# A change to a kernel

A Trainium2 kernel in Tile for eight cores. Each change is traced through the code before it is run; then its result is given, and at the end why.

## The inputs

From the reference program:

~~~python
D_MODEL = 1024
BATCH = 1
SEQ = 512
DEPTH = 2
MEM_LEN = 256
RET_HEADS = 4
RET_DK = 64
RET_DV = 128
RET_CHUNK = 256
MOBA_HEADS = 4
MOBA_DH = 64
MOBA_BLOCK = 256
MOBA_TOPK = 3
MOBA_QCHUNK = 32
MEM_HEADS = 4
MEM_DH = 64
N_GROUPS = 4
EXPERTS_PER_GROUP = 4
N_EXPERTS = N_GROUPS * EXPERTS_PER_GROUP
TOPK_IN_GROUP = 2
EXPERT_FF = 512
EPS = 1e-6
PAD_MULT = 256
RET_QK = RET_HEADS * RET_DK
RET_V = RET_HEADS * RET_DV
MOBA_W = MOBA_HEADS * MOBA_DH
MEM_W = MEM_HEADS * MEM_DH
D_MIX = RET_V + MOBA_W + MEM_W
IN_SPLITS = [RET_QK, RET_QK, RET_V, RET_V, MOBA_W, MOBA_W, MOBA_W, MEM_W]
D_IN = sum(IN_SPLITS)
SPLIT_POINTS = [int(v) for v in np.cumsum(IN_SPLITS)[:-1]]
kernel_name = "hymba_retention_moba_memory_hmoe"
_drawn_inputs = setup_float32
def setup_float32(seed: int = 0) -> dict:
    key = jax.random.key(0)
    ks = jax.random.split(key, 24)
    f32 = jnp.float32
    def nrm(k, shape, fan_in):
        return jax.random.normal(k, shape, f32) * (fan_in ** -0.5)
    def gain(k, shape):
        return 1.0 + 0.02 * jax.random.normal(k, shape, f32)
    return {
        "x": jax.random.normal(ks[0], (BATCH, SEQ, D_MODEL), f32),
        "mem": jax.random.normal(ks[1], (BATCH, MEM_LEN, D_MODEL), f32),
        "norm1_g": gain(ks[2], (DEPTH, D_MODEL)),
        "w_in": nrm(ks[3], (DEPTH, D_MODEL, D_IN), D_MODEL),
        "ret_norm_g": gain(ks[4], (DEPTH, RET_HEADS, RET_DV)),
        "moba_qn_g": gain(ks[5], (DEPTH, MOBA_DH)),
        "moba_kn_g": gain(ks[6], (DEPTH, MOBA_DH)),
        "mem_norm_g": gain(ks[7], (DEPTH, D_MODEL)),
        "w_mem_kv": nrm(ks[8], (DEPTH, D_MODEL, 2 * MEM_W), D_MODEL),
        "mem_qn_g": gain(ks[9], (DEPTH, MEM_DH)),
        "mem_kn_g": gain(ks[10], (DEPTH, MEM_DH)),
        "w_out": nrm(ks[11], (DEPTH, D_MIX, D_MODEL), D_MIX),
        "norm2_g": gain(ks[12], (DEPTH, D_MODEL)),
        "w_router_grp": nrm(ks[13], (DEPTH, D_MODEL, N_GROUPS), D_MODEL),
        "b_router_grp": 0.01 * jax.random.normal(ks[14], (DEPTH, N_GROUPS), f32),
        "w_router_exp": nrm(ks[15], (DEPTH, D_MODEL, N_EXPERTS), D_MODEL),
        "b_router_exp": 0.01 * jax.random.normal(ks[16], (DEPTH, N_EXPERTS), f32),
        "w_exp_gate": nrm(ks[17], (DEPTH, N_EXPERTS, D_MODEL, EXPERT_FF), D_MODEL),
        "w_exp_up": nrm(ks[18], (DEPTH, N_EXPERTS, D_MODEL, EXPERT_FF), D_MODEL),
        "w_exp_down": nrm(ks[19], (DEPTH, N_EXPERTS, EXPERT_FF, D_MODEL), EXPERT_FF),
    }
def setup_float32(seed=0):
    import zlib
    import numpy as np
    out = dict(_drawn_inputs(seed))
    spreads = {}
    factors = {'moba_qn_g': 4.79,
     'moba_kn_g': 4.806,
     'mem_norm_g': 5.296,
     'mem_qn_g': 7.809,
     'mem_kn_g': 8.0,
     'b_router_exp': 3.018,
     'ret_norm_g': 2.91}
    for name, (base, spread) in spreads.items():
        noise = np.random.default_rng([zlib.crc32(name.encode()), seed]).standard_normal(out[name].shape)
        drawn = base * np.exp(spread * noise) if base else spread * noise
        out[name] = __import__('jax').numpy.asarray(drawn.astype(out[name].dtype))
    for name, factor in factors.items():
        out[name] = (out[name] * factor).astype(out[name].dtype)
    return out
def setup_inputs():
    return {k: jnp.asarray(v).astype(jnp.bfloat16) for k, v in setup_float32(0).items()}
~~~

## The kernel

This version passes the check below. Parts that the changes do not touch are left out, as marked.

~~~python
import numpy as np
import ml_dtypes
import concourse.bass as bass
from concourse import mybir
BF = mybir.dt.bfloat16
F16 = mybir.dt.float16
F32 = mybir.dt.float32
I32 = mybir.dt.int32
A = mybir.AluOpType
AF = mybir.ActivationFunctionType
AX = mybir.AxisListType
G8 = [list(range(8))]
EPS = 1e-6
C = 96
ROUNDS = -(-512 // C)
def input_shard_spec():
    ex = (None, ("core_a", "core_b", "hbm"), None, None)
    return {
        "w_out": (None, None, "hbm"),
        "w_router_grp": (None, "hbm", None),
        "w_router_exp": (None, "hbm", None),
        "w_exp_gate": ex,
        "w_exp_up": ex,
        "w_exp_down": ex,
    }
# ... lines 26 to 53 left out
def kernel(tc, ins, outs):
    nc = tc.nc
    V, S, T, P, SY = nc.vector, nc.scalar, nc.tensor, nc.gpsimd, nc.sync
# ... lines 57 to 70 left out
    def ps(dt=F32):
        if over[0]:
            return pd.tile([128, 512 if dt == F32 else 1024], dt, tag="pd", name="pdt")
        return pp.tile([128, 512 if dt == F32 else 1024], dt, tag="ps", name="pst")
    TAGS = {"hT0": "bigA", "hT1": "bigA", "xa0": "bigA", "xa1": "bigA", "fa": "bigA", "yx0": "bigA", "yx1": "bigA",
# ... lines 76 to 78 left out
            "xgT0": "xgT", "xgT1": "xgT", "ksq": "m3", "kn": "m10",
            "sqj": "sqj", "sqj2": "m13", "PT": "m8", "hth0": "m12", "hth1": "m13", "tg": "m7",
            "Pm": "m2"}
    BUFS = {"bigA": 2, "xres": 2}
    def sb(shape, dt, name, pool=None, **k):
        if pool is None and name in TAGS:
            k["tag"] = TAGS[name]
            if k["tag"] in BUFS and BUFS[k["tag"]] > 1:
                k["bufs"] = BUFS[k["tag"]]
        return (pool or ap_).tile(shape, dt, name=name, **k)
    def dep(later, earlier, sync=True):
        tc.add_manual_dep(later.ins, earlier.ins.name,
                          mybir.DependencyInfo(mybir.DependencyClass.Sync if sync else mybir.DependencyClass.NoSync,
                                               mybir.DependencyReason.DATA), reason="order")
    cid = sb([128, 128], BF, "cid", cp)
    S.dma_start(out=cid[:], in_=dr["cb"][:, 0, :])
    vrow = sb([8, 128], BF, "vrow", cp)
    S.dma_start(out=vrow[:], in_=ins["norm1_g"][0].rearrange("(k p) -> k p", p=128))
# ... lines 97 to 101 left out
    S.dma_start(out=vrow3[:], in_=ins["mem_norm_g"][:, :].rearrange("l (k p) -> (l k) p", p=128))
# ... lines 103 to 118 left out
    COLS = ((0, 64, hd * 64 + q4 * 1536), (64, 64, hd * 64 + q4 * 1536 + 256),
            (128, 64, hd * 128 + q4 * 1792 - hq * 64 + 512), (192, 64, hd * 128 + q4 * 1472 - hq * 64 + 576),
            (256, 128, hd * 128 + 1024))
    def load_win(l, part=range(5), gate=None):
        wv = ins["w_in"][l].rearrange("(k p) n -> p k n", p=128)
        for a in part:
            c0, n, off = COLS[a]
            off = nc.s_assert_within(SY.snap(off), 0, 2560 - n, skip_runtime_bounds_check_because="pid < 8 bounds every column offset")
            d = SY.dma_start(out=wi[l][:, :, c0:c0 + n], in_=wv[:, :, bass.ds(off, n)])
            if gate is not None:
                dep(d, gate)
    load_win(0, range(4))
    wm = [sb([128, 8, 128], BF, f"wm{l}", wp) for l in range(2)]
    def load_wm(l):
        v = ins["w_mem_kv"][l].rearrange("(k p) n -> p k n", p=128)
        SY.dma_start(out=wm[l][:, :, 0:64], in_=v[:, :, bass.ds(hd * 64, 64)])
        SY.dma_start(out=wm[l][:, :, 64:128], in_=v[:, :, bass.ds(hd * 64 + 256, 64)])
# ... lines 136 to 160 left out
    def load_wout(l, gate=None):
        w = ins["w_out"][l]
        for d in (SY.dma_start(out=wo[l][:, 0:4, :], in_=w[0:512, :].rearrange("(k p) n -> p k n", p=128)),
                  SY.dma_start(out=wo[l][0:64, 4:8, :], in_=w[512:768, :].rearrange("(k p) n -> p k n", p=64)),
                  SY.dma_start(out=wo[l][64:128, 4:8, :], in_=w[768:1024, :].rearrange("(k p) n -> p k n", p=64))):
            if gate is not None:
                dep(d, gate)
    def load_moe(l, part, gate=None, half=None):
        e, kind = part
        t, n = {"g": (wg, "w_exp_gate"), "u": (wu, "w_exp_up"), "d": (wd, "w_exp_down")}[kind]
        ks = slice(0, t[l].shape[2]) if half is None else slice(4 * half, 4 * half + 4)
        d = SY.dma_start(out=t[l][:, e, ks], in_=ins[n][l, e].rearrange("(k p) n -> p k n", p=128)[:, ks])
        if gate is not None:
            dep(d, gate)
    load_wout(0)
    def load_router(l):
        SY.dma_start(out=wr[l][:, :, 0:4], in_=ins["w_router_grp"][l].rearrange("(k p) n -> p k n", p=128))
        SY.dma_start(out=wr[l][:, :, 4:20], in_=ins["w_router_exp"][l].rearrange("(k p) n -> p k n", p=128))
        SY.dma_start(out=bb[l][:, 0:4], in_=ins["b_router_grp"][l:l + 1, :].to_broadcast([128, 4]))
        SY.dma_start(out=bb[l][:, 4:20], in_=ins["b_router_exp"][l:l + 1, :].to_broadcast([128, 16]))
# ... lines 181 to 196 left out
    def warm(n, lhs=None, p=None):
        p = ps() if p is None else p
        m = None
        for _ in range(n):
            m = T.matmul(p[:], lhsT=(ones_16[:] if lhs is None else lhs), rhs=wrm[:], start=True, stop=True)
        return m
# ... lines 203 to 212 left out
    def rcol_from(ss, n, name):
        sd = sb([128, n], F32, name + "_sd")
        S.activation(sd[:], ss, AF.Sqrt, bias=eps[:], scale=1.0 / 1024)
        r = sb([128, n], F32, name)
        V.reciprocal(r[:], sd[:])
        return r
    def newton_steps(out, t, a, iters):
        r = [lambda: V.tensor_scalar(out=a.bitcast(I32), in0=t.bitcast(I32), scalar1=1, scalar2=None, op0=A.arith_shift_right),
             lambda: V.tensor_scalar(out=out.bitcast(I32), in0=a.bitcast(I32), scalar1=-1, scalar2=0x5F3759DF, op0=A.mult, op1=A.add)]
        for _ in range(iters):
            r += [lambda: V.tensor_tensor(out=a, in0=out, in1=out, op=A.mult),
                  lambda: V.scalar_tensor_tensor(out=a, in0=a, scalar=-0.5, in1=t, op0=A.mult, op1=A.mult),
                  lambda: V.scalar_tensor_tensor(out=out, in0=a, scalar=1.5, in1=out, op0=A.add, op1=A.mult)]
        return r
    def newton(out, t, a, iters):
        for f in newton_steps(out, t, a, iters):
            f()
    def weave(*lists):
        lists = [list(x) for x in lists]
        while any(lists):
            for x in lists:
                if x:
                    x.pop(0)()
    hT0 = sb([128, 4, 2, 4, 128], F16, "hT0")
    ss0 = sb([128, 4], F32, "ss0")
    sqj = sb([128, 1024], BF, "sqj")
    sqj2 = sb([128, 1024], BF, "sqj2")
    S.activation(sqj[:], x_sb[:, 0, :], AF.Square, accum_out=ss0[:, 0:1])
    for c in range(2):
        for k2 in range(4):
# ... lines 243 to 247 left out
            for a in range(2):
# ... lines 249 to 253 left out
                else:
                    eva = S.activation(dst, src, AF.Copy, scale=vec[:, k:k + 1])
        if c == 0:
            warm(3)
    sq3 = V.tensor_tensor_reduce(out=sqj2[:], in0=x_sb[:, 3, :], in1=x_sb[:, 3, :], scale=1.0, scalar=0.0,
                                 op0=A.mult, op1=A.add, accum_out=ss0[:, 3:4])
    dep(sq3, evl, False)
    for i in (1, 2):
        sqa = S.activation(sqj[:], x_sb[:, i, :], AF.Square, accum_out=ss0[:, i:i + 1])
        dep(sqa, eva, False)
    rc0 = sb([128, 4], F32, "rc0")
# ... lines 265 to 269 left out
    def eps0():
        V.tensor_scalar(out=ev0[:], in0=ss0[:], scalar1=EPS / 1024, scalar2=EPS * EPS, op0=A.mult, op1=A.add)
# ... lines 272 to 278 left out
    V.tensor_scalar(out=vec2[:, 16:18], in0=vec2[:, 16:18], scalar1=0.5, scalar2=None, op0=A.mult)
# ... lines 280 to 297 left out
        def rest():
            (P if l else V).tensor_tensor(out=whi[:, :, 64:128], in0=wm[l][:, :, 64:128], in1=gb, op=A.mult)
# ... lines 300 to 316 left out
    def mem_sq_v(junk):
        V.tensor_tensor_reduce(out=junk, in0=mem_sb[:, 0, :], in1=mem_sb[:, 0, :], scale=1.0, scalar=0.0, op0=A.mult, op1=A.add,
                               accum_out=ssm[:, 0:1])
    def mem_sq():
        S.activation(sqj[:], mem_sb[:, 1, :], AF.Square, accum_out=ssm[:, 1:2])
        nt = sb([128, 2], F32, "nwt2")
        na = sb([128, 2], F32, "nwa2")
        return [lambda: V.tensor_scalar(out=nt[:], in0=ssm[:], scalar1=1.0 / 1024, scalar2=EPS, op0=A.mult, op1=A.add),
                lambda: V.tensor_scalar(out=evm[:], in0=nt[:], scalar1=EPS, scalar2=None, op0=A.mult)
                ] + newton_steps(rcm[:], nt[:], na[:], 2)
    def mem_kv_mm(l):
        pk = ps()
        for i in range(2):
            for k in range(8):
                mt = memT[:, k, i * 128:(i + 1) * 128]
                T.matmul(pk[:, i * 128:(i + 1) * 128], lhsT=mt, rhs=whl[l][:, k, 0:128], start=(k == 0), stop=False)
                T.matmul(pk[:, i * 128:i * 128 + 64], lhsT=mt, rhs=whl[l][:, k, 128:192], start=False, stop=(k == 7))
        return pk[:, 0:256].rearrange("p (i c) -> p i c", i=2)
    def mem_kv_fin(l, pkv, kvs=None):
# ... lines 336 to 343 left out
        for i in range(2):
            S.activation(ksq[:, i, :], pkv[:, i, 0:64], AF.Square, accum_out=sk[:, i:i + 1])
        if kvs is not None:
            S.copy(kvs[:], pkv)
            pkv = kvs
        P.memset(vm[:, :, 64:66], 1.0)
        def vals_():
            for i in range(2):
                S.activation(vm[:, i, 0:64], pkv[:, i, 64:128], AF.Copy, scale=rcm[:, i:i + 1])
        ch = [lambda: V.scalar_tensor_tensor(out=gkm[:, l, :], in0=gkb[:, l, 0, :], scalar=0.125, in1=gkb[:, l, 1, :], op0=A.mult, op1=A.mult),
              lambda: V.scalar_tensor_tensor(out=nt[:], in0=sk[:], scalar=1.0 / 64, in1=evm[:], op0=A.mult, op1=A.add)]
        ch += newton_steps(rk[:], nt[:], na[:], 2)
        def mul(dst, i):
            return lambda: V.scalar_tensor_tensor(out=dst[:, i], in0=pkv[:, i, 0:64], scalar=rk[:, i:i + 1], in1=gkm[:, l, :],
                                                  op0=A.mult, op1=A.mult)
# ... lines 359 to 362 left out
    def mem_kT(hl2, act=None):
        pt = ps(F16)
        for i in range(2):
            T.transpose(pt[:, i * 128:(i + 1) * 128], hl2[:, i].rearrange("p a b -> p (a b)"), ident16)
        kt = sb([128, 256], F16, "kT2", tag="kT2")
        (V.tensor_copy if act is None else S.copy)(kt[:], pt[:, 0:256])
        return kt
    kvs = sb([128, 2, 128], F32, "kvs", cp)
    x_own = xo_bf
    def hk(hT, k):
        return hT[:, :, k // 4, k % 4, :]
    def hl(hT, k, i):
        return hT[:, i, k // 4, k % 4, :]
    KA, KB = (0, 1, 4, 5), (2, 3, 6, 7)
    def dup(y, lo, hi):
        return y[lo:hi, :, 0, :], y[lo:hi, :, 1, :]
    def f4(a):
        return a.rearrange("p (j t) -> p j t", j=4)
    def bc3(r, n):
        return r.unsqueeze(2).to_broadcast([r.shape[0], r.shape[1], n])
    def finish(yt, y, gain):
        for h in range(2):
# ... lines 385 to 394 left out
            else:
                S.activation(d, src, AF.Copy, scale=1.0 if gain is None else gain)
    def mix_ret(l, hT, rc, y):
        w = wi[l]
# ... lines 399 to 404 left out
        V.tensor_scalar(out=rh[:], in0=rc[:], scalar1=0.5, scalar2=None, op0=A.mult)
        r2 = sb([128, 4], F32, "rsq", tag="rsq")
        V.tensor_tensor(out=r2[:], in0=rc[:], in1=rc[:], op=A.mult)
        pqk = ps()
        def vg(c0, ks=range(8), p=None):
            if p is None:
                p = pd.tile([128, 512], F32, tag="pd", name="pdt")
            for i in range(4):
                for k in ks:
                    T.matmul(p[:, i * 128:(i + 1) * 128], lhsT=hl(hT, k, i), rhs=w[:, k, c0:c0 + 128], start=(k == 0 and i == 0),
                             stop=(k == 7 and i == 3))
            return p
        def qk(ks):
            for k in ks:
                T.matmul(pqk[:], lhsT=w[:, k, 0:128], rhs=hk(hT, k), start=(k == 0), stop=(k == 7))
# ... lines 420 to 439 left out
        V.tensor_tensor(out=m1[:], in0=qkr[:], in1=rot[:, 0, :], op=A.mult)
        m2 = sb([128, 512], F16, "m2t", tag="m3")
        V.tensor_tensor(out=m2[:], in0=prt[:], in1=rot[:, 1, :], op=A.mult)
        V.tensor_tensor(out=kT[:], in0=m1[64:128, :], in1=m2[64:128, :], op=A.add)
        V.tensor_tensor(out=qT[:], in0=m1[0:64, :], in1=m2[0:64, :], op=A.add)
        for g in range(4):
            S.activation(v[:, g, :], pvv[:, g * 128:(g + 1) * 128], AF.Copy, scale=rc[:, g:g + 1])
        pgg = vg(256)
        for g in range(4):
            S.activation(th[:, g, :], pgg[:, g * 128:(g + 1) * 128], AF.Tanh, scale=rh[:, g:g + 1])
        pt = sb([128, 4, 512], F16, "ptd", tag="m7")
        for kb in range(4):
# ... lines 452 to 458 left out
        for i in range(4):
            for kb in range(i + 1):
                T.matmul(po[:, i * 128:(i + 1) * 128], lhsT=pt[:, kb, (i - kb) * 128:(i - kb + 1) * 128], rhs=v[:, kb, :],
                         start=(kb == 0), stop=(kb == i))
            S.activation(osq[:], po[:, i * 128:(i + 1) * 128], AF.Square, accum_out=so[:, i:i + 1])
        V.scalar_tensor_tensor(out=sg[:], in0=th[:], scalar=1.0, in1=f4(pgg[:]), op0=A.add, op1=A.mult)
        t1 = sb([128, 4, 128], F32, "t1", tag="m13")
        t1_ = V.tensor_tensor(out=t1[:], in0=f4(po[:]), in1=sg[:], op=A.mult)
        V.tensor_tensor(out=so[:], in0=so[:], in1=r2[:], op=A.mult)
# ... lines 468 to 471 left out
        sd = sb([128, 4], F32, "sd", tag="sd")
        S.activation(sd[:], so[:], AF.Sqrt, bias=eps[:], scale=1.0 / 128)
        V.reciprocal(sd[:], sd[:])
        V.tensor_tensor(out=sd[:], in0=sd[:], in1=r2[:], op=A.mult)
# ... lines 476 to 480 left out
    def mix_soft(l, hT, rc, ev, y):
# ... lines 482 to 505 left out
        def proj(c, ks=range(8)):
            if len(pj) == c:
                p = pd.tile([128, 512], F32, tag="pd", name="pdt")
                pj.append(p[:].rearrange("p (i s) -> p i s", i=2))
            for i in range(2):
                for k in ks:
                    T.matmul(pj[c][:, i, :], lhsT=hl(hT, k, 2 * c + i), rhs=w[:, k, 0:256], start=(k == 0 and i == 0), stop=(k == 7 and i == 1))
        def raw(c):
            cs = slice(2 * c, 2 * c + 2)
            p = pj[c]
            q_ = S.activation(sqs[:, cs, :], p[:, :, 0:192], AF.Square)
            S.copy(nr[:, cs, 0, :], p[:, :, 0:64])
            S.copy(nr[:, cs, 1:3, :], p[:, :, 128:192].unsqueeze(2).to_broadcast([128, 2, 2, 64]))
            return q_
        def norms(c):
            cs = slice(2 * c, 2 * c + 2)
            return [lambda: V.tensor_reduce(out=nt[:, cs, :], in_=sqs[:, cs, :].rearrange("p i (h d) -> p i h d", h=3), axis=AX.X, op=A.add),
                    lambda: V.scalar_tensor_tensor(out=nt[:, cs, :], in0=nt[:, cs, :], scalar=1.0 / 64, in1=bc3(ev[:, cs], 3),
                                                   op0=A.mult, op1=A.add)
                    ] + newton_steps(fac[:, cs, :], nt[:, cs, :], na[:, cs, :], 2) + [
                lambda: V.tensor_tensor(out=nr[:, cs, 3, :], in0=pj[c][:, :, 64:128], in1=bc3(fac[:, cs, 1], 64), op=A.mult)]
        def vals(c):
            for i in range(2):
                g = 2 * c + i
                S.activation(va[:, g, 0:64], pj[c][:, i, 192:256], AF.Copy, scale=rc[:, g:g + 1])
        def qTr(c):
            p1 = ps(F16)
            for i in range(2):
                T.transpose(p1[0:64, i * 128:(i + 1) * 128], nr[:, 2 * c + i, 0, :], ident16)
            S.copy(qT[:, 256 * c:256 * c + 256], p1[0:64, 0:256])
        def cqT(c):
            p1 = ps(F16)
            for i in range(2):
                T.transpose(p1[:, i * 128:(i + 1) * 128], nr[:, 2 * c + i, 1:3, :].rearrange("p a b -> p (a b)"), ident16)
            S.copy(cq[:, 256 * c:256 * c + 256], p1[:, 0:256])
        def kTr(c):
            p1 = pd.tile([128, 1024], F16, tag="pd", name="pdt") if l else ps(F16)
            for i in range(2):
                T.transpose(p1[0:64, i * 128:(i + 1) * 128], nr[:, 2 * c + i, 3, :], ident16)
            S.activation(kT[:, 256 * c:256 * c + 256], p1[0:64, 0:256], AF.Copy, scale=vk[0:64, l:l + 1])
        def mem_mm(h, n=0):
            p = ps()
            warm(n, p=p)
            for a in range(2):
                i = 2 * h + a
                T.matmul(p[:, a * 256:(a + 1) * 256], lhsT=cq[:, i * 128:(i + 1) * 128], rhs=kT2[:], start=True, stop=True)
            rs = slice(2 * h, 2 * h + 2)
            def exps():
                for a in range(2):
                    i = 2 * h + a
                    S.activation(pM[:, 2 * i:2 * i + 2, :].rearrange("p a b -> p (a b)"), p[:, a * 256:(a + 1) * 256], AF.Exp,
                                 bias=nb[:, i, 1:2], scale=fac[:, i, 2:3])
            return [lambda: V.tensor_reduce(out=mx[:, rs, 1], in_=p[:].rearrange("p (a m) -> p a m", a=2), axis=AX.X, op=A.max),
                    lambda: V.scalar_tensor_tensor(out=nb[:, rs, 1], in0=mx[:, rs, 1], scalar=-1.0, in1=fac[:, rs, 2],
                                                   op0=A.mult, op1=A.mult)], exps
        def moba_mm(i, nw=0):
            n = (i + 1) * 128
            b0 = i * (i + 1) // 2
            p = ps()
            warm(nw, p=p)
            T.matmul(p[:, 0:n], lhsT=qT[:, i * 128:n], rhs=kT[:, 0:n], start=True, stop=False)
            T.matmul(p[:, i * 128:n], lhsT=identb, rhs=mS, start=False, stop=True)
            def exps():
                S.activation(pS[:, b0:b0 + i + 1, :].rearrange("p a b -> p (a b)"), p[:, 0:n], AF.Exp, bias=nb[:, i, 0:1],
                             scale=fac[:, i, 0:1])
            return [lambda: V.tensor_reduce(out=mx[:, i, 0:1], in_=p[:, 0:n], axis=AX.X, op=A.max),
                    lambda: V.scalar_tensor_tensor(out=nb[:, i, 0:1], in0=mx[:, i, 0:1], scalar=-1.0, in1=fac[:, i, 0:1],
                                                   op0=A.mult, op1=A.mult)], exps
        def mobaT(lo, hi):
            p = ps(F16)
            for b in range(lo, hi):
                T.transpose(p[:, (b - lo) * 128:(b - lo + 1) * 128], pS[:, b, :], ident16)
            V.tensor_copy(tS[:, lo:hi, :].rearrange("p a b -> p (a b)"), p[:, 0:(hi - lo) * 128])
        def memTr(h):
            p = ps(F16)
            for b in range(4):
                T.transpose(p[:, b * 128:(b + 1) * 128], pM[:, 4 * h + b, :], ident16)
            d = tM[:, 4 * h:4 * h + 4, :].rearrange("p a b -> p (a b)")
            V.tensor_copy(d, p[:, 0:512])
        def mobaPV():
            po = ps()
            for i in range(4):
                for kb in range(i + 1):
                    T.matmul(po[:, i * 66:(i + 1) * 66], lhsT=tS[:, i * (i + 1) // 2 + kb, :], rhs=va[:, kb, :], start=(kb == 0), stop=(kb == i))
            pov = po[:, 0:264].rearrange("p (i s) -> p i s", i=4)
            def scale_():
                V.reciprocal(den[:, :, 0], pov[:, :, 64])
                V.tensor_tensor(out=yt[:, :, 0:64], in0=pov[:, :, 0:64], in1=bc3(den[:, :, 0], 64), op=A.mult)
            return scale_
        def memPV():
            pom = ps()
            for i in range(4):
                for kb in range(2):
                    T.matmul(pom[:, i * 66:(i + 1) * 66], lhsT=tM[:, 2 * i + kb, :], rhs=vm[:, kb, :], start=(kb == 0), stop=(kb == 1))
            pov = pom[:, 0:264].rearrange("p (i s) -> p i s", i=4)
            def scale_():
                V.reciprocal(den[:, :, 1], pov[:, :, 64])
                V.tensor_tensor(out=yt[:, :, 64:128], in0=pov[:, :, 0:64], in1=bc3(den[:, :, 1], 64), op=A.mult)
            return scale_
        if l:
            for c in range(2):
                proj(c, KA)
            proj(0, KB)
        else:
            proj(0)
        raw(0)
        if l:
            proj(1, KB)
            raw(1)
            cqT(0)
            qTr(0)
            warm(2)
            cqT(1)
            qTr(1)
            vals(0)
            vals(1)
            r0, x0 = mem_mm(0)
            r1, x1 = mem_mm(1)
            n0, n1 = norms(0), norms(1)
            weave(n0[0:3])
            weave(n0[3:-1], n1[0:6])
            weave(n0[-1:])
            weave(n1[6:-1], r0)
            weave(n1[-1:], r1)
            warm(2)
            kTr(0)
            x0()
            ra, xa_ = moba_mm(0, 2)
            rb, xb_ = moba_mm(1)
            kTr(1)
            x1()
            r2_, x2 = moba_mm(2)
            r3, x3 = moba_mm(3)
            weave(ra, rb)
            xa_()
            xb_()
            weave(r2_)
            x2()
            weave(r3)
            x3()
            memTr(0)
            memTr(1)
            mobaT(0, 6)
            sc_ = memPV()
            mobaT(6, 10)
            sc_()
            mobaPV()()
            warm(2)
            finish(yt, y, None)
            warm(7)
        else:
            mem_sq_v(pM[:].rearrange("p a b -> p (a b)").bitcast(BF))
            eps0()
            wv = mem_w(0)
            ev_ = mem_T()
            mn = mem_sq()
            n0, n1 = norms(0), norms(1)
            weave(n0[0:1])
            wv()
            weave(ev_)
            proj(1)
            raw(1)
            pkv = mem_kv_mm(0)
            hl2, vm, ch, vm_ = mem_kv_fin(0, pkv, kvs)
            qTr(0)
            cqT(0)
            weave(n0[1:5], rcs[0:4], mn[0:2])
            weave(n0[5:-1], mn[2:6], rcs[4:8])
            weave(n0[-1:], n1[0:1])
            warm(1)
            kTr(0)
            weave(ch[0:5], n1[1:5], mn[6:], rcs[8:])
            qTr(1)
            cqT(1)
            weave(ch[5:10], n1[5:-1])
            vals(0)
            vals(1)
            vm_()
            ra, xa_ = moba_mm(0)
            rb, xb_ = moba_mm(1)
            weave(n1[-1:] + [ra[0], ch[10], ch[11], rb[0], ch[12], ra[1], ch[13], rb[1]])
            warm(3)
            kTr(1)
            r2_, x2 = moba_mm(2)
            r3, x3 = moba_mm(3)
            xa_()
            xb_()
            kT2 = mem_kT(hl2, True)
            r0, x0 = mem_mm(0)
            r1, x1 = mem_mm(1)
            weave(r2_)
            x2()
            weave(r3)
            mem_w(1)()
            x3()
            weave(r0)
            x0()
            weave(r1)
            x1()
            mobaT(0, 6)
            mobaT(6, 10)
            memTr(0)
            sc_ = mobaPV()
            memTr(1)
            sc_()
            warm(2)
            memPV()()
            warm(3)
            finish(yt, y, None)
            warm(5)
    rc, ev, hT = rc0, ev0, hT0
    for l in range(2):
        y = sb([128, 4, 2, 128], F16, f"y{l}")
        with tc.If(pid < 4) as cmp:
            mix_ret(l, hT, rc, y)
        with cmp.Else():
            with tc.manual_schedule(engines={mybir.EngineType.PE, mybir.EngineType.Activation, mybir.EngineType.DVE, mybir.EngineType.Pool}):
                mix_soft(l, hT, rc, ev, y)
        yr = sb([128, 8, 128], F16, f"yr{l}")
        with tc.collective(replica_groups=G8, shared_outs=[yr[:]], sems=1) as cc:
            inc = cc.remote_dma_broadcast_einops(yr[:], y[:].rearrange("p j b t -> p (j b) t"), remote_sem=cc.sems[0],
                                                 rearrange="R p S t -> S p R t")
            if l == 0:
                pv4 = ps(BF)
                T.transpose(pv4[:, 0:24], vrow4[:, :], identb[0:24, 0:24])
                V.tensor_copy(vec4[:], pv4[:, 0:24])
            warm(4 if l else 3)
            cc.wait_inc(cc.sems[0], inc, acquire=[yr[:]])
        yo32 = sb([128, 1024], F32, f"yo{l}", tag="yo")
        P.memset(yo32[:], 0.0)
        yo = yo32[:].bitcast(F16).rearrange("p (k f) -> p k f", k=8)
        xm = sb([128, 512], F32, f"xm{l}")
        xg = sb([128, 512], F16, f"xg{l}")
        xgT = sb([128, 4, 128], F16, f"xgT{l}")
        sq2 = sb([128, 2], F32, f"sq2{l}")
        for h in range(2):
            cs = slice(h * 256, h * 256 + 256)
            po = ps()
            for k in range(8):
                m = T.matmul(po[:, 0:256], lhsT=yr[:, k, :], rhs=wo[l][:, k, cs], start=(k == 0), stop=(k == 7))
                if k == 0 and h == 0:
                    e2 = m
            V.tensor_tensor(out=xg[:, cs], in0=po[:, 0:256], in1=x_own[:, cs], op=A.add)
            V.tensor_tensor(out=xm[:, cs], in0=po[:, 0:256], in1=x_own[:, cs], op=A.add)
            S.activation(sqj[:, 0:256], xm[:, cs], AF.Square, accum_out=sq2[:, h:h + 1])
        if l == 0:
            load_moe(0, (1, "g"), e2, 1)
        else:
            wd[1] = sb([128, 2, 4, 1024], BF, "wd1", wp, tag="wd")
            load_moe(1, (1, "u"), e2, 0)
        st = sb([128, 24], F32, f"st{l}")
        V.memset(st[:, 21:24], 0.0)
        for h in range(2):
            g = 16 + 4 * l + 2 * h
            ptx = ps(F16)
            for kk in range(2):
                if h and kk:
                    ptx = ps(F16)
                T.transpose(ptx[:, kk * 128:(kk + 1) * 128], xg[:, (2 * h + kk) * 128:(2 * h + kk + 1) * 128], ident16)
                if h and kk:
                    V.tensor_scalar(out=xgT[:, 3, :], in0=ptx[:, 128:256], scalar1=vec4[:, g + 1:g + 2], scalar2=None, op0=A.mult)
                else:
                    S.activation(xgT[:, 2 * h + kk, :], ptx[:, kk * 128:(kk + 1) * 128], AF.Copy, scale=vec4[:, g + kk:g + kk + 1])
        V.tensor_tensor(out=st[:, 20:21], in0=sq2[:, 0:1], in1=sq2[:, 1:2], op=A.add)
        pl = ps()
        for kk in range(4):
            T.matmul(pl[:, 0:20], lhsT=xgT[:, kk, :], rhs=wr[l][:, kk, :], start=(kk == 0), stop=(kk == 3))
        V.tensor_copy(st[:, 0:20], pl[:, 0:20])
        xa = sb([128, 8, 512], F16, f"xa{l}")
        sa = sb([128, 8, 24], F32, f"sa{l}")
        with tc.collective(replica_groups=G8, shared_outs=[xa[:], sa[:]], sems=2) as cc:
            inc2 = cc.remote_dma_broadcast_einops(sa[:], st[:], remote_sem=cc.sems[1], repeat="R p f -> S p R f")
            inc = cc.remote_dma_broadcast_einops(xa[:], xg[:], remote_sem=cc.sems[0], repeat="R p f -> S p R f")
            cc.wait_inc(cc.sems[1], inc2, acquire=[sa[:]])
            cc.wait_inc(cc.sems[0], inc, acquire=[xa[:]])
        ms = es2.enter_context(tc.manual_schedule(engines={mybir.EngineType.PE, mybir.EngineType.Activation, mybir.EngineType.DVE}))
        if l == 0:
            wm_ = None
            pkv = mem_kv_mm(1)
            warm(8)
        else:
            wm_ = warm(16, xgT[:, 0, :])
        yoA = memT[:].bitcast(F16)
        P.memset(memT[:].rearrange("p k f -> p (k f)").bitcast(F32), 0.0)
        sm = sb([128, 4, 24], F32, f"sm{l}")
        sav = sa[:].rearrange("p (j b) f -> p j b f", b=2)
        e3 = V.tensor_tensor(out=sm[:, :, 20:21], in0=sav[:, :, 0, 20:21], in1=sav[:, :, 1, 20:21], op=A.add)
        V.tensor_tensor(out=sm[:, :, 0:20], in0=sav[:, :, 0, 0:20], in1=sav[:, :, 1, 0:20], op=A.add)
        sd2 = sb([128, 4], F32, f"r2_{l}_sd")
        S.activation(sd2[:], sm[:, :, 20], AF.Sqrt, bias=eps[:], scale=1.0 / 1024)
        r2 = sb([128, 4], F32, f"r2_{l}")
        if l == 0:
            mst["hl2"], mst["vm"], ch_, vm_ = mem_kv_fin(1, pkv, kvs)
            vm_()
        S.activation(jk[:], eps[:], AF.Exp)
        lg = sb([128, 4, 20], F32, f"lg{l}")
        V.tensor_tensor(out=lg[:], in0=bb[l][:].unsqueeze(1).to_broadcast([128, 4, 20]), in1=sd2[:].unsqueeze(2).to_broadcast([128, 4, 20]), op=A.mult)
        V.tensor_tensor(out=lg[:], in0=lg[:], in1=sm[:, :, 0:20], op=A.add)
        if l == 0:
            for part in ((1, "u"), (0, "d"), (1, "d")):
                load_moe(0, part, e3)
            wi[1] = sb([128, 8, 384], BF, "wi1", wp, tag="wi")
            load_win(1, gate=e3)
            load_router(1)
        else:
            load_moe(1, (1, "u"), e3, 1)
            load_moe(1, (0, "d"), e3)
            load_moe(1, (1, "d"), e3)
        gmax = sb([128, 4], F32, f"gmax{l}")
        em = sb([128, 4, 4], F32, f"em{l}")
        emv, myv = lg[:, :, bass.ds((pid // 2) * 4 + 4, 4)], lg[:, :, bass.ds(pid * 2 + 4, 2)]
        my = sb([128, 4, 2], F32, f"my{l}")
        cmp_ = sb([128, 4, 2, 4], F32, f"cmp{l}")
        V.tensor_tensor(out=cmp_[:], in0=emv.unsqueeze(2).to_broadcast([128, 4, 2, 4]),
                        in1=myv.unsqueeze(3).to_broadcast([128, 4, 2, 4]), op=A.is_gt)
        V.tensor_reduce(out=gmax[:], in_=lg[:, :, 0:4], axis=AX.X, op=A.max)
        sg_ = sb([128, 4], F32, f"selg{l}")
        above = sb([128, 4, 2], F32, f"above{l}")
        V.tensor_reduce(out=above[:], in_=cmp_[:], axis=AX.X, op=A.add)
        V.tensor_tensor(out=sg_[:].unsqueeze(2), in0=lg[:, :, bass.ds(pid // 2, 1)], in1=gmax[:].unsqueeze(2), op=A.is_ge)
        selb = sb([128, 8], BF, f"selb{l}")
        sel = selb[:].rearrange("p (a b) -> p a b", b=2)
        V.scalar_tensor_tensor(out=sel, in0=above[:], scalar=1.5, in1=sg_[:].unsqueeze(2).to_broadcast([128, 4, 2]),
                               op0=A.is_lt, op1=A.mult)
        V.reciprocal(r2[:], sd2[:])
        pp_ = ps()
        T.matmul(pp_[:, 0:8], lhsT=tri, rhs=selb[:], start=True, stop=False)
        for i in range(3):
            n = 3 - i
            T.matmul(pp_[:, 2 * (i + 1):8].rearrange("p (a b) -> p a b", b=2), lhsT=onesb,
                     rhs=selb[:, 2 * i:2 * i + 2].unsqueeze(1).to_broadcast([128, n, 2]), start=False, stop=(i == 2))
        pc = ps()
        for i in range(4):
            T.matmul(pc[0:1, 0:2], lhsT=onesb[:, 0:1], rhs=selb[:, 2 * i:2 * i + 2], start=(i == 0), stop=(i == 3))
        warm(4 if l else 2)
        posm = sb([128, 4, 2], F32, f"posm{l}")
        V.scalar_tensor_tensor(out=posm[:].rearrange("p a b -> p (a b)"), in0=pp_[:, 0:8], scalar=1.0,
                               in1=selb[:], op0=A.add, op1=A.mult)
        def build(r):
            Pm = sb([128, 4, 2, C], F16, f"Pm{l}", tag="m2")
            iot = io
            if r:
                iot = sb([128, C], F16, "iot", tag="iot")
                V.tensor_scalar(out=iot[:], in0=io[:], scalar1=float(r * C), scalar2=None, op0=A.add)
            for i in range(4):
                for e in range(2):
                    b_ = (P if i == 3 and r == 0 else V).tensor_scalar(out=Pm[:, i, e, :], in0=iot[:], scalar1=posm[:, i, e:e + 1],
                                                                       scalar2=r2[:, i:i + 1], op0=A.is_equal, op1=A.mult)
                    if i == 3:
                        last = b_
                    else:
                        lastv = b_
            return Pm, last, lastv
        Pm0, pml, pmv = build(0)
        cnt = sb([1, 1], F32, f"cnt{l}")
        V.tensor_reduce(out=cnt[:], in_=pc[0:1, 0:2], axis=AX.X, op=A.max)
        cnti = sb([1, 1], I32, f"cnti{l}")
        V.tensor_copy(cnti[:], cnt[:])
        m1 = sb([128, 4], F32, f"eta{l}")
        V.tensor_copy(em[:], emv)
        V.tensor_copy(my[:], myv)
        late = V.tensor_reduce(out=m1[:], in_=em[:], axis=AX.X, op=A.max)
        eq = sb([128, 4, 4], F32, f"eq{l}")
        V.tensor_tensor(out=eq[:], in0=em[:], in1=m1[:].unsqueeze(2).to_broadcast([128, 4, 4]), op=A.is_equal)
        V.scalar_tensor_tensor(out=eq[:], in0=eq[:], scalar=-1e30, in1=em[:], op0=A.mult, op1=A.add)
        m2 = sb([128, 4], F32, f"etb{l}")
        V.tensor_reduce(out=m2[:], in_=eq[:], axis=AX.X, op=A.max)
        ex = sb([128, 4, 7], F32, f"ex{l}")
        late = V.tensor_tensor(out=ex[:, :, 0:4], in0=lg[:, :, 0:4], in1=gmax[:].unsqueeze(2).to_broadcast([128, 4, 4]), op=A.subtract)
        V.tensor_tensor(out=ex[:, :, 4:5], in0=m2[:].unsqueeze(2), in1=m1[:].unsqueeze(2), op=A.subtract)
        V.tensor_tensor(out=ex[:, :, 5:7], in0=my[:], in1=m1[:].unsqueeze(2).to_broadcast([128, 4, 2]), op=A.subtract)
        V.tensor_tensor(out=ex[:], in0=ex[:], in1=r2[:].unsqueeze(2).to_broadcast([128, 4, 7]), op=A.mult)
        ysb = sb([128, 2, 8, 256], F16, f"ys{l}")
        ys = [ysb[:, h] for h in range(2)]
        def gather(Pm):
            tg = sb([128, 8, 2, C], F16, "tg", tag="tg")
            def ev(p, k, eng):
                n = len(k)
                if eng is V:
                    V.tensor_tensor(out=tg[:, k[0]:k[0] + n].rearrange("p a e c -> p a (e c)"),
                                    in0=p[:, 0:n * 2 * C].rearrange("p (a s) -> p a s", a=n),
                                    in1=vec4[:, 8 * l + k[0]:8 * l + k[0] + n].unsqueeze(2).to_broadcast([128, n, 2 * C]), op=A.mult)
                else:
                    for a in range(n):
                        S.activation(tg[:, k[a]].rearrange("p e c -> p (e c)"), p[:, a * 2 * C:(a + 1) * 2 * C], AF.Copy,
                                     scale=vec4[:, 8 * l + k[a]:8 * l + k[a] + 1])
            def mm(p, k, i, a, st, sp):
                T.matmul(p[:, a * 2 * C:(a + 1) * 2 * C], lhsT=xa[:, 2 * i + k // 4, (k % 4) * 128:(k % 4 + 1) * 128],
                         rhs=Pm[:, i].rearrange("p e c -> p (e c)"), start=st, stop=sp)
            if over[0]:
                for k2 in range(4):
                    p = ps()
                    for a in range(2):
                        for i in range(4):
                            mm(p, 2 * k2 + a, i, a, i == 0, i == 3)
                    ev(p, (2 * k2, 2 * k2 + 1), S if k2 % 2 else V)
                return tg
            plan = [((0, 1), (2, 3)), ((4, 5),), ((6,),), ((7,),)]
            banks = []
            for part in plan:
                pk = [ps() for _ in part]
                for i in range(4):
                    for p, ks in zip(pk, part):
                        for a, k in enumerate(ks):
                            mm(p, k, i, a, i == 0 and a == 0, i == 3 and a == len(ks) - 1)
                banks += list(zip(pk, part))
            for (p, ks), eng in zip(banks, (S, S, V, S, V)):
                ev(p, ks, eng)
            return tg
        def slots(Pm, sfx):
            pw = ps()
            for e in range(2):
                for i in range(4):
                    T.matmul(pw[0:C, e:e + 1], lhsT=Pm[:, i, e, :], rhs=wtb[:, i, e:e + 1], start=(i == 0), stop=(i == 3))
            ws = sb([C, 2], F32, "ws", tag="ws" + sfx)
            V.tensor_scalar(out=ws[:], in0=pw[0:C, 0:2], scalar1=0.5, scalar2=None, op0=A.mult)
            return ws
        def slotT(Pm, sfx):
            ptp = ps(F16)
            for e in range(2):
                for i in range(4):
                    T.transpose(ptp[0:C, (e * 4 + i) * 128:(e * 4 + i + 1) * 128], Pm[:, i, e, :], ident16)
            PT = sb([C, 2, 4, 128], F16, "PTs", tag="m9" if sfx else "PT")
            S.copy(PT[:, 0].rearrange("p b c -> p (b c)"), ptp[0:C, 0:512])
            V.tensor_copy(PT[:, 1].rearrange("p b c -> p (b c)"), ptp[0:C, 512:1024])
            return PT
        def gate_up(tg, e, sfx):
            pg_, pu = ps(), ps()
            for f in range(4):
                for k in range(8):
                    T.matmul(pg_[:, f * C:(f + 1) * C], lhsT=wg[l][:, e, k, f * 128:(f + 1) * 128], rhs=tg[:, k, e, :], start=(k == 0), stop=(k == 7))
            for f in range(4):
                for k in range(8):
                    T.matmul(pu[:, f * C:(f + 1) * C], lhsT=wu[l][:, e, k, f * 128:(f + 1) * 128], rhs=tg[:, k, e, :], start=(k == 0), stop=(k == 7))
            th = sb([128, 4 * C], F32, f"hth{e}", tag=f"hth{e}")
            S.activation(th[:], pg_[:, 0:4 * C], AF.Tanh, scale=0.5)
            V.scalar_tensor_tensor(out=th[:], in0=th[:], scalar=1.0, in1=pg_[:, 0:4 * C], op0=A.add, op1=A.mult)
            hid = sb([128, 4, C], F16, f"hid{e}", tag=f"m{4 + e}" if sfx else f"hid{e}")
            V.tensor_tensor(out=hid[:].rearrange("p a b -> p (a b)"), in0=th[:], in1=pu[:, 0:4 * C], op=A.mult)
            return hid
        def down_mm(hid, e, h):
            p = ps()
            for f in range(4):
                T.matmul(p[0:C, :], lhsT=hid[:, f, :], rhs=wd[l][:, e, f, :].rearrange("p (b g c) -> p g b c", b=2, g=2)[:, h],
                         start=(f == 0), stop=(f == 3))
            return p
        def down_ev(p, e, ws, sfx=""):
            ye = sb([C, 512], F16, f"yeh{e}", tag=("m6", "m11")[e]) if sfx else sb([C, 512], F16, f"yeh{e}", tag=f"yeh{e}", bufs=2)
            if e == 0:
                S.activation(ye[:], p[0:C, :], AF.Copy, scale=ws[:, e:e + 1])
            else:
                V.tensor_scalar(out=ye[:], in0=p[0:C, :], scalar1=ws[:, e:e + 1], scalar2=None, op0=A.mult)
            return ye
        def half_rows(t, i):
            return t[:, 2 * i:2 * i + 2, :].rearrange("p b f -> p (b f)")
        def pre_mm(extra):
            r = {}
            for i in (2,):
                r[i] = ps()
                T.matmul(r[i][:], lhsT=ident16, rhs=half_rows(extra, i), start=True, stop=False)
            return r
        def scatter(yv, PT, dst, extra=None, pre=None):
            for i in range(4):
                pre_i = pre is not None and i in pre
                p = pre[i] if pre_i else ps()
                d = half_rows(dst, i)
                for e in range(2):
                    T.matmul(p[:], lhsT=PT[:, e, i, :], rhs=yv[e][:], start=(e == 0 and not pre_i), stop=(e == 1))
                if pre_i:
                    S.copy(d, p[:])
                else:
                    V.tensor_tensor(out=d, in0=p[:], in1=d if extra is None else half_rows(extra, i), op=A.add)
# ... lines 978 to 980 left out
        V.tensor_reduce(out=gs[:], in_=ex[:, :, 0:4], axis=AX.X, op=A.add)
        den = sb([128, 4], F32, f"den{l}")
        V.scalar_tensor_tensor(out=den[:], in0=ex[:, :, 4], scalar=1.0, in1=gs[:], op0=A.add, op1=A.mult)
        V.reciprocal(den[:], den[:])
        var = sb([128, 4], F32, f"var{l}")
        V.tensor_scalar(out=var[:], in0=sm[:, :, 20], scalar1=1.0 / 1024, scalar2=EPS, op0=A.mult, op1=A.add)
        V.tensor_tensor(out=den[:], in0=den[:], in1=var[:], op=A.mult)
        wt = sb([128, 4, 2], F32, f"wt{l}")
        V.tensor_tensor(out=wt[:], in0=ex[:, :, 5:7], in1=den[:].unsqueeze(2).to_broadcast([128, 4, 2]), op=A.mult)
        wtb = sb([128, 4, 2], BF, f"wtb{l}")
        V.tensor_tensor(out=wtb[:], in0=wt[:], in1=sel, op=A.mult)
# ... lines 992 to 1019 left out
        if l == 0:
            xmh = sb([128, 512], F16, "xmh", tag="m3")
            xml = sb([128, 512], F16, "xml", tag="m1")
            late = P.tensor_copy(xmh[:], xm[:])
            dep(late, pml, False)
            P.tensor_tensor(out=xml[:], in0=xm[:], in1=xmh[:], op=A.subtract)
            x_own = sb([128, 512], F32, "x_own1")
            s1 = sb([128, 2], F32, "s1")
# ... lines 1028 to 1036 left out
        def reduce_T(h):
            for fb in range(2):
# ... lines 1039 to 1048 left out
                else:
                    S.activation(xhT[:, xs], p[:, fs], AF.Copy, scale=g)
        def reduce_half(h, w_):
            p = ps()
            for k in range(8):
                m = T.matmul(p[:, 0:256], lhsT=ident16, rhs=yx[h][:, k, :], start=(k == 0), stop=(k == 7))
                if k == 0 and w_ is not None:
                    dep(m, w_, False)
            cs = slice(h * 256, h * 256 + 256)
            if l == 0:
                V.tensor_tensor(out=x_own[:, cs], in0=p[:, 0:256], in1=xm[:, cs], op=A.add)
                S.activation(sqj[:, 0:256], x_own[:, cs], AF.Square, accum_out=s1[:, h:h + 1])
            else:
                V.tensor_tensor(out=fo[:, cs], in0=p[:, 0:256], in1=xm[:, cs], op=A.add)
        with tc.collective(replica_groups=G8, shared_outs=[yx[0], yx[1]] + shared, sems=5 - l) as cc:
            inc = cc.remote_dma_broadcast_einops(yx[0], ys[0], remote_sem=cc.sems[0], rearrange="R p S f -> S p R f")
# ... lines 1065 to 1111 left out
~~~

## The check

Each version is built for the chip and then run in the instruction-level simulator with its race detector on. The run must end, and the outputs must be finite and agree with the reference within bounds. A version can fail by a data race, a semaphore race, a deadlock, NaN or inf, wrong values, a read of memory that it has not written, or a refusal by the build. The simulator fills memory that was never written with NaN and refuses most reads of bytes that still belong to an earlier tile. Tile gives a tile its slot at its first write; tiles of one tag take their slots in the order in which the code first writes them, while other ready work may be reordered; a deadlock over slots is found when the kernel is built.

## Change 1, to the kernel above

~~~diff
--- before.py
+++ after.py
@@ -747,7 +747,8 @@
                     e2 = m
             V.tensor_tensor(out=xg[:, cs], in0=po[:, 0:256], in1=x_own[:, cs], op=A.add)
             V.tensor_tensor(out=xm[:, cs], in0=po[:, 0:256], in1=x_own[:, cs], op=A.add)
-            S.activation(sqj[:, 0:256], xm[:, cs], AF.Square, accum_out=sq2[:, h:h + 1])
+            if h == 0:
+                S.activation(sqj[:, 0:256], xm[:, cs], AF.Square, accum_out=sq2[:, h:h + 1])
         if l == 0:
             load_moe(0, (1, "g"), e2, 1)
         else:
@@ -766,6 +767,8 @@
                     V.tensor_scalar(out=xgT[:, 3, :], in0=ptx[:, 128:256], scalar1=vec4[:, g + 1:g + 2], scalar2=None, op0=A.mult)
                 else:
                     S.activation(xgT[:, 2 * h + kk, :], ptx[:, kk * 128:(kk + 1) * 128], AF.Copy, scale=vec4[:, g + kk:g + kk + 1])
+        V.tensor_tensor_reduce(out=sqj[:, 256:512], in0=xm[:, 256:512], in1=xm[:, 256:512], scale=1.0, scalar=0.0, op0=A.mult, op1=A.add,
+                               accum_out=sq2[:, 1:2])
         V.tensor_tensor(out=st[:, 20:21], in0=sq2[:, 0:1], in1=sq2[:, 1:2], op=A.add)
         pl = ps()
         for kk in range(4):
~~~

### Trace

1. Hunk 1: in the `for h in range(2)` loop after the output projection, the ScalarE Square over `xm[:, cs]` with `accum_out=sq2[:, h:h + 1]` is now issued only for h = 0. It touches `sqj[:, 0:256]`, `xm` columns 0 to 255 and `sq2[:, 0:1]`. Hunk 2: after the transposes into `xgT`, VectorE gains a `tensor_tensor_reduce` with out `sqj[:, 256:512]`, both inputs `xm[:, 256:512]`, and accumulator output `sq2[:, 1:2]`. No PSUM bank, semaphore, tag or shape changes.

2. Is the full sum of squares still formed? For h = 0, `cs` is 0:256 and ScalarE accumulates into column 0. For h = 1, `cs` was 256:512 and column 1 was ScalarE's; the new instruction squares exactly 256:512, with `scale=1.0, scalar=0.0`, multiplies, then adds. Column 1 holds the sum of 256 squares with seed 0. The same form is already written as `sq3` with `accum_out=ss0[:, 3:4]`. The value agrees apart from rounding.

3. Who writes `sq2[:, 1:2]` before `V.tensor_tensor(out=st[:, 20:21], in0=sq2[:, 0:1], in1=sq2[:, 1:2], op=A.add)`? The new instruction stands directly above that add in code, so the tracker sees write then read. Both are on VectorE. The Trainium skill's Vector page warns that the DRAIN does not make a same-engine read-after-write safe; here the dependence is between tiles that Tile tracks, and Tile generates the semaphore. Is this inside a manual schedule that might change that? `ms = es2.enter_context(tc.manual_schedule(...))` comes later in each trip, after the second collective. For l = 1, whether the l = 0 `ms` is closed is in left-out lines; program order is write before read either way, and a manual schedule that keeps that order leaves the tracked dependence.

4. Does `xm[:, 256:512]` hold data by then? `V.tensor_tensor(out=xm[:, cs], ...)` at h = 1 wrote it earlier, on VectorE. The tile `xm{l}` has its own name and later readers such as `P.tensor_copy(xmh[:], xm[:])` remain; its slot is live. The access closes.

5. Is the scratch output safe? `sqj` is one tile [128, 1024] BF, allocated once under tag "sqj", and written at first by `S.activation(sqj[:], x_sb[:, 0, :], ...)`. Columns 256:512 were last written by full-width squares, in the preamble or in `mem_sq` on the branch of cores 4 to 7. Those are ScalarE writes, so the new VectorE write is a cross-engine write-after-write. Tile's access history orders it with a semaphore. Is `sqj` reallocated for another tile? The `TAGS` entry maps only "sqj" to "sqj"; no other printed name does. In trip l = 0 ScalarE writes `sqj[:, 0:256]` at h = 0 and again in `reduce_half`; these are bytes 0 to 511 of the partition while the new output is bytes 512 to 1023, disjoint. For l = 1 VectorE overwrites its own junk. No one reads `sqj`.

6. Are the operands legal? Both inputs are the same SBUF float32 view starting at partition 0, so the two inputs share a quadrant and the hang condition for unequal quadrants is absent. Output BF in SBUF at byte 512 is aligned. The accumulator output is float32. Low-precision accumulation check: `sq3` has BF junk and a float32 accumulator too, with BF `sqj2`. Here `sq2` is F32, so the accumulated value is not narrowed. The mixture of F32 inputs and BF junk differs from `sq3` only if `x_sb` is BF, which is left out; the elementwise output type is a plain conversion.

7. Does the accumulator sum the float32 products or rounded BF ones? Were they rounded, the relative error per term would be at most 2^-9 with mixed signs, averaging over 256 terms to far less; its use is `sm[:, :, 20]` as a mean square, scaling all logits and weights together. Expert selection compares `lg` entries built with `sd2` only against the bias, so a shift that small rarely moves a rank. The compute is FP32 internally, so the exposure is small.

8. Could the later position deadlock or reorder? VectorE now does one more instruction before the `st` add; its inputs come from work already issued. The last `xgT` evacuation at h = 1, kk = 1 is on VectorE, earlier; ScalarE waits on nothing new. The PSUM rotation through `ps()` is untouched, since no call moved. `st[:, 20:21]` is written before `inc2` sends `st`, and `sa` arrives through `cc.sems[1]` as before; semaphore counts are unchanged.

9. Removed ScalarE write of `sq2[:, 1:2]`: any other reader? Only the `st` add is printed. Both columns are still written in both trips, l = 0 and l = 1.

10. Weighing: no fault was found. The riskiest new access is the VectorE accumulator write to `sq2[:, 1:2]` read at once by the `st[:, 20:21]` add; it closes by the code order of these two lines and Tile's tracked dependence. A residual doubt is rounding near a router tie. The forecast is a pass.

Verdict before the run: it passes the check (chance of passing: 92 in 100).

### Result

The version passed the check.

## Why change 1 passed

A near version deadlocked:

~~~text
concourse.bass_interp.DeadlockException: Deadlock detected!
Tile yo0_845 (needed by I-846, InstMemset from kernel.py::735) is waiting for a slot of tag 'yo' of pool 'ap' (bufs=1); all of that tag's slots are held by mem_sb_148.
Tile t1_452 (needed by I-300, BassTileConditionalBlock from kernel.py::719) is waiting for a slot of tag 'm13' of pool 'ap' (bufs=1); all of that tag's slots are held by sqj2_214.
If the tiles on a line above must be live at the same time, raise bufs= for their tag or give some of them another tag.
[cut]
~~~

From that version to this one:

~~~diff
--- before.py
+++ after.py
@@ -768,5 +768,5 @@
                 else:
                     S.activation(xgT[:, 2 * h + kk, :], ptx[:, kk * 128:(kk + 1) * 128], AF.Copy, scale=vec4[:, g + kk:g + kk + 1])
-        V.tensor_tensor_reduce(out=sqj2[:, 0:256], in0=xm[:, 256:512], in1=xm[:, 256:512], scale=1.0, scalar=0.0, op0=A.mult, op1=A.add,
+        V.tensor_tensor_reduce(out=sqj[:, 256:512], in0=xm[:, 256:512], in1=xm[:, 256:512], scale=1.0, scalar=0.0, op0=A.mult, op1=A.add,
                                accum_out=sq2[:, 1:2])
         V.tensor_tensor(out=st[:, 20:21], in0=sq2[:, 0:1], in1=sq2[:, 1:2], op=A.add)
~~~

The fragile point is which scratch tile takes the discarded squares. `TAGS` maps `sqj2` to "m13", the tag that `mix_ret` gives `t1` (`tag="m13"`), and the message gives it bufs=1. In the near version `sqj2[:, 0:256]` is written after the If/Else that holds `t1`. So `sqj2`, first written at `sq3`, cannot be released before that late access. `t1` needs the slot inside the block, and the late access follows the block through `y`, the broadcast and `xm`. The message's second line states this: `t1_452`, needed by the conditional block I-300, waits while `sqj2_214` holds "m13". The rule comes from the message and the stated slot rule; that an If is scheduled as one unit closes the circle.

The first line is likely a consequence. `mem_sb` is read inside the Else arm of the same If/Else (`mem_sq_v`, `mem_sq`), so the blocked block keeps it alive, and `yo0` cannot take "yo".

This version writes `sqj[:, 256:512]`. Among the printed entries only "sqj" maps to tag "sqj", and the code before the change already used that tile after the If/Else of both trips: `S.activation(sqj[:, 0:256], xm[:, cs], ...)` in each trip and `reduce_half` in trip l = 0. No printed tile waits for its slot. The value reaches `st` through `sq2[:, 1:2]`, written just before the add.

On a chip. No chip run of this version is shown, and a pass in the simulator leaves that open.

The trace in hindsight. The forecast was right. Step 5 decided it: it checked that no other printed name shares tag "sqj" and that bytes 0 to 511 and 512 to 1023 are disjoint. The trace did not say that a late use of an "m13" scratch would deadlock, and its last step named the `sq2` read as the riskiest access rather than the scratch's lifetime.

Step 7 is false in "scaling all logits and weights together": `lg` adds `bb` times `sd2` to the unscaled `sm`, so the norm scales only the bias there; `r2` scales `ex` later. Its bound of 2^-9 is also wrong: bfloat16 keeps 8 significant bits, so rounding to nearest errs by up to 2^-8 per term.

Steps 3, 5 and 6 touched left-out lines (closing of `ms`, part of `TAGS`, dtype of `x_sb`). The pass settles, in the simulator, the rounding doubt, the operand check and the ordering.

To carry over. When an added instruction borrows an old scratch tile, check which tiles share its tag and whether one of them must be first written between the scratch's earlier use and the new one, especially inside an If block that the new use depends on.
